# A change to a kernel

A Trainium2 kernel in raw Bass. Each change is traced through the code before it is run; then its result is given, and at the end why.

## The inputs

From the reference program:

~~~python
D_MODEL = 2048
BATCH = 1
SEQ = 512
DEPTH = 1
CHUNK = 64
Q_BLOCK = 128
N_MIXERS = 3
N_HEADS = 4
HEAD_DIM = 256
ATTN_WIDTH = N_HEADS * HEAD_DIM
DIFF_QK_DIM = HEAD_DIM // 2
D_FF = -(-8 * D_MODEL // (3 * 256)) * 256
RMS_EPS = 1e-6
DIFF_EPS = 1e-5
ALIBI_MAX_EXP = 8.0
HI = lax.Precision.HIGHEST
kernel_name = "chunk_causal_hybrid_fox_stickbreak_diffattn"
_drawn_inputs = setup_inputs
def setup_inputs(seed: int = 0) -> dict:
    key = jax.random.key(seed)
    keys = jax.random.split(key, 20)
    D, H, A = D_MODEL, N_HEADS, ATTN_WIDTH
    n_fox = len(range(0, DEPTH, N_MIXERS))
    n_sb = len(range(1, DEPTH, N_MIXERS))
    n_diff = len(range(2, DEPTH, N_MIXERS))
    def nrm(i, shape, scale):
        return jax.random.normal(keys[i], shape, jnp.float32) * scale
    return {
        "x": nrm(0, (BATCH, SEQ, D), 1.0),
        "norm_mix": 1.0 + nrm(1, (DEPTH, D), 0.02),
        "fox_w_in": nrm(2, (n_fox, D, 3 * A + H), D ** -0.5),
        "fox_b_f": 2.0 + nrm(3, (n_fox, H), 0.5),
        "fox_w_out": nrm(4, (n_fox, A, D), A ** -0.5),
        "sb_w_in": nrm(5, (n_sb, D, 3 * A), D ** -0.5),
        "sb_w_out": nrm(6, (n_sb, A, D), A ** -0.5),
        "diff_w_in": nrm(7, (n_diff, D, 3 * A), D ** -0.5),
        "diff_lambda_q1": nrm(8, (n_diff, DIFF_QK_DIM), 0.1),
        "diff_lambda_k1": nrm(9, (n_diff, DIFF_QK_DIM), 0.1),
        "diff_lambda_q2": nrm(10, (n_diff, DIFF_QK_DIM), 0.1),
        "diff_lambda_k2": nrm(11, (n_diff, DIFF_QK_DIM), 0.1),
        "diff_subln": 1.0 + nrm(12, (n_diff, HEAD_DIM), 0.02),
        "diff_w_out": nrm(13, (n_diff, A, D), A ** -0.5),
        "norm_ffn": 1.0 + nrm(14, (DEPTH, D), 0.02),
        "ffn_w_gate_up": nrm(15, (DEPTH, D, 2 * D_FF), D ** -0.5),
        "ffn_w_down": nrm(16, (DEPTH, D_FF, D), D_FF ** -0.5),
        "final_norm": 1.0 + nrm(17, (D,), 0.02),
    }
def setup_inputs(seed=0):
    import zlib
    import numpy as np
    out = dict(_drawn_inputs(seed))
    spreads = {}
    factors = {'norm_mix': 4.331, 'norm_ffn': 4.0, 'final_norm': 2.822}
    for name, (base, spread) in spreads.items():
        noise = np.random.default_rng([zlib.crc32(name.encode()), seed]).standard_normal(out[name].shape)
        drawn = base * np.exp(spread * noise) if base else spread * noise
        out[name] = __import__('jax').numpy.asarray(drawn.astype(out[name].dtype))
    for name, factor in factors.items():
        out[name] = (out[name] * factor).astype(out[name].dtype)
    return out
~~~

## The kernel

This version passes the check below. Parts that the changes do not touch are left out, as marked.

~~~python
from contextlib import ExitStack
import concourse.bass as bass
from concourse import mybir
F32 = mybir.dt.float32
F32R = mybir.dt.float32r
ALU = mybir.AluOpType
ACT = mybir.ActivationFunctionType
AX = mybir.AxisListType.X
P = 128
SLAB = 2048
RAW = 3
RING = 2
BANK = 512
RMS_EPS = 1e-6
FLT_MAX = 3.4028234e38
QK, VV = 4, 2
PER_HEAD = QK + VV
PASSES = ((0, 0), (0, 1), (1, 0))
class At:
    def __init__(self, off, per=0, i=0):
        assert per % (RAW * RING) == 0
        self.off, self.per, self.i = off, per, i
        self.raw, self.ring = off % RAW, off % RING
    def count(self, more=0):
        return self.per * self.i + (self.off + more)
    def landed(self):
        return (16 * (self.per // RAW)) * self.i + 16 * (self.off // RAW + 1)
    def plus(self, j):
        return At(self.off + j, self.per, self.i)
def fox_layer(nc, x, norm_mix, w_in, b_f, w_out, norm_ffn, w_gu, w_down, norm_out, out):
    _, S, D = x.shape
    H = b_f.shape[1]
    A = w_out.shape[1]
    HD = A // H
    F = w_down.shape[1]
    NT, ND = S // P, D // P
    NH = HD // P
    NK = A // P
    NC = D // BANK
    OWN = (3, 2)
    G = 4
    GROUPS = F // P // G
    FFN = 3 * G
    SCALE = HD ** -0.5
    FIRST_WO = PER_HEAD * H
    FIRST_FFN = FIRST_WO + 2 * NC
    SLABS = FIRST_FFN + FFN * GROUPS
    TRI = NT * (NT + 1) // 2 * P
# ... lines 49 to 53 left out
    PT_BANKS = len(pt_cols)
# ... lines 55 to 60 left out
    with ExitStack() as ctx:
        def sb(name, shape, dt=F32):
            return ctx.enter_context(nc.sbuf_tensor(name, shape, dt))
        def sem(name):
            return ctx.enter_context(nc.semaphore(name))
        def f32(ap):
            return ap.bitcast(F32)
        hT = [sb(f"hT_{n}", [P, ND, S], F32R) for n in ("hi", "lo")]
        split = [sb(f"split_{n}", [P, RING, SLAB], F32R) for n in ("hi", "lo")]
        raw = sb("raw", [P, RAW, SLAB])
        oT = [sb(f"oT_{n}", [P, NK, S], F32R) for n in ("hi", "lo")]
        tmp = sb("tmp", [P, 4, BANK])
        ident = sb("ident", [P, P])
        bound = sb("bound", [P, P])
        with nc.sbuf_tensor("xres", [P, NT, D], F32) as xres, nc.sbuf_tensor("gain", [P, D], F32) as gain:
# ... lines 76 to 98 left out
        ps = ctx.enter_context(nc.psum_tensor("ps", [P, 8, BANK], F32))
        PROJ = (0, 1)
        PVB = (2, 3)
        GATE = PVB[0]
        SC = (4, 5, 6, 7)
        YB = ((0, 1, 7, 4), (2, 3, 5, 6))
        GU = ((2, 3), (0, 1))
# ... lines 106 to 152 left out
        o_ready = sem("o_ready")
        y_done = sem("y_done")
        added = sem("added")
        silu_done = sem("silu_done")
        a_done = sem("a_done")
        a_hi = sem("a_hi")
        a_ready = sem("a_ready")
        block = ctx.enter_context(nc.Block())
        def tmp_row(tb):
            return tmp[:, :, :].rearrange("p a b -> p (a b)")[:, p_at[tb]:p_at[tb] + (tb + 1) * P]
        def pad(part):
            return oT[0][:, part * 4:(part + 1) * 4, :].rearrange("p a b -> p (a b)").rearrange(
                "p (k n) -> p k n", n=P)
        def own_chunks(norm, tb, q):
            return NT * sum(OWN[:norm]) + OWN[norm] * tb + q + 1
        def shared_chunks(norm, tb, q):
            return NT * (norm * NC - sum(OWN[:norm])) + (NC - OWN[norm]) * tb + q - OWN[norm] + 1
        def wait_normalised(eng, norm, tb, q):
            if q < OWN[norm]:
                eng.wait_ge(h_ready, own_chunks(norm, tb, q))
            else:
                eng.wait_ge(h_pool, shared_chunks(norm, tb, q))
        DOWN = [(cb, tb) for cb in range(NC) for tb in range(NT)]
        LAST_DOWN = DOWN[:NT * (NC - 2)] + [(2, 0), (2, 1), (3, 0), (3, 1), (2, 2), (3, 2), (2, 3), (3, 3)]
        def nth(cb, tb, last=True):
            return (LAST_DOWN if last else DOWN).index((cb, tb)) + 1
        def squared(cb, tb):
            return NT + NT * NC + nth(cb, tb)
        def weighed(cb, tb):
            return [at for at in LAST_DOWN if at[0] < NC - 1].index((cb, tb)) + 1
        def y(tb, cb):
            return xres[:, tb, cb * BANK:(cb + 1) * BANK]
        def turned(norm, tb, q):
            if norm == 0:
                return (PROJ + PVB if tb == 1 else SC)[q], (0, 0, 1, 3)[tb] * NC + q - NC + 1 if tb > 1 else 0
            return YB[0][q], NT * NC * norm + (tb - 1) * NC + q + 1 if tb else 0
        def wait_used(eng, at):
            n = at.off
            if n < FIRST_WO:
                eng.wait_ge(slab_used, at.per * at.i + (n + 1))
            elif n < FIRST_FFN:
                cb, second = divmod(n - FIRST_WO, 2)
                if second:
                    eng.wait_ge(y_done, NT * (cb + 1))
                else:
                    eng.wait_ge(slab_used, FIRST_WO + cb + 1)
            else:
                j = n - FIRST_FFN
                if j < 2 * G:
                    eng.wait_ge(slab_used, (2 * G) * at.i + (FIRST_WO + NC + j + 1))
                else:
                    eng.wait_ge(y_done, (NT * NC) * at.i + (NT * NC + NT * (j - 2 * G + 1)))
        def slab(parts, at, part, tile, cols):
            return parts[part][:, at.ring, tile * cols:(tile + 1) * cols]
        @block.sync
        def _(sp):
            def load(at, view, source, first=False):
                if not first:
                    sp.wait_ge(lo_ready, at.count(1 - RAW))
                sp.dma_start(view, source).then_inc(raw_in[at.raw], 16)
            def tile_of(at, cols):
                return raw[:, at.raw, :].rearrange("p (k n) -> p k n", n=cols)
            def load_head(h):
                at = At(0, PER_HEAD, h)
                for j in range(PER_HEAD):
                    a = at.plus(j)
                    col = h * HD + ((j // NH) * A + (j % NH) * P)
                    load(a, tile_of(a, P), w_in_v[:, :, bass.ds(col, P)],
                         first=isinstance(h, int) and j < RAW)
            for tb in range(NT):
                sp.dma_start(xres[:, tb, :], x_v[:, tb, :]).then_inc(x_in[tb], 16)
# ... lines 224 to 233 left out
            for j in range(2 * NC):
                a = At(FIRST_WO + j)
                cb, kt = j // 2, (j % 2) * (NK // 2)
                load(a, tile_of(a, BANK), w_out_v[:, kt:kt + NK // 2, cb * BANK:(cb + 1) * BANK])
            with sp.Fori(0, GROUPS) as g:
                at = At(FIRST_FFN, FFN, g)
                for j in range(2 * G):
# ... lines 241 to 245 left out
            for tb in range(NT):
                for q, ready, count in ((1, out_act, 1), (3, out_dve, 1), (0, out_dve, 2), (2, out_act, 2)):
                    sp.wait_ge(ready, 2 * tb + count)
                    sp.dma_start(out_v[:, tb, q * BANK:(q + 1) * BANK], y(tb, q)).then_inc(out_done, 16)
            sp.wait_ge(out_done, 16 * NT * NC)
        @block.gpsimd
        def _(pool):
# ... lines 253 to 260 left out
            for part in range(2):
                nc.gpsimd.memset(oT[0][:, part * 4:(part + 1) * 4, :].bitcast(F32), 0.0).then_inc(const_set, 1)
            nc.gpsimd.affine_select(out=bound[:], in_=bound[:], compare_op=ALU.is_ge, fill=-FLT_MAX, base=0,
                                    pattern=[[-1, P]], channel_multiplier=1).then_inc(const_set, 1)
# ... lines 265 to 267 left out
            def step(ins):
                nonlocal steps
                steps += 1
                ins.then_inc(var_step, 1)
                pool.wait_ge(var_step, steps)
# ... lines 273 to 309 left out
        CONSTS = 10
        @block.scalar
        def _(act):
            def split_hi(at, first=False):
                act.wait_ge(raw_in[at.raw], at.landed())
                if not first:
                    wait_used(act, at.plus(-RING))
                nc.scalar.activation(split[0][:, at.ring, :], raw[:, at.raw, :], ACT.Copy).then_inc(hi_ready, 1)
            def take_hT(norm, tb, chunks=range(NC)):
                for q in chunks:
                    act.wait_ge(h_turned, 4 * NT * norm + 4 * tb + q + 1)
                    nc.scalar.activation(hT[0][:, 4 * q:4 * q + 4, tb * P:(tb + 1) * P],
                                         ps[:, turned(norm, tb, q)[0], :].rearrange("p (c t) -> p c t", t=P),
                                         ACT.Copy).then_inc(hT_hi, 1)
            def scale(norm, tb):
                act.wait_ge(rstd_ready, NT * norm + tb + 1)
                for q in range(OWN[norm], NC):
                    if tb:
                        act.wait_ge(h_turned, 4 * NT * norm + 4 * tb + q - 3)
                    nc.scalar.activation(tmp[:, q, :], y(tb, q), ACT.Copy,
                                         scale=rstd[:, tb:tb + 1]).then_inc(scaled, 1)
            def softmax(h):
                for tb in range(NT):
                    act.wait_ge(max_ready, NT * h + (tb + 1))
                    nc.scalar.activation(tmp_row(tb), ps[:, SC[tb], 0:(tb + 1) * P], ACT.Exp,
                                         bias=negmax[:, tb:tb + 1],
                                         accum_out=rowsum[:, tb:tb + 1]).then_inc(exp_done, 1)
            def take_v(h):
                for b in range(2):
                    act.wait_ge(vt_done, 2 * h + (b + 1))
                    nc.scalar.activation(v[0][:, 2 * b:2 * b + 2, :],
                                         ps[:, PVB[b], :].rearrange("p (t d) -> p t d", d=HD),
                                         ACT.Copy).then_inc(v_hi, 1)
            def take_pT(h):
                for b in range(PT_BANKS):
                    act.wait_ge(pt_done, PT_BANKS * h + (b + 1))
                    nc.scalar.activation(pT[0][:, b * BANK:b * BANK + pt_cols[b]], ps[:, SC[b], 0:pt_cols[b]],
                                         ACT.Copy).then_inc(pt_hi, 1)
            def take_o(h):
                for d in range(NH):
                    act.wait_ge(pv_done, NH * h + (d + 1))
                    nc.scalar.activation(oT[0][:, h * NH + d, :], ps[:, PVB[d], :], ACT.Copy).then_inc(o_hi, 1)
            def take_qk(h, at, j):
                wait_used(act, at.plus(j))
                nc.scalar.activation(qk[j // NH][0][:, j % NH, :], ps[:, PROJ[j % 2], :], ACT.Copy,
                                     scale=SCALE if j < NH else 1.0).then_inc(qk_hi, 1)
            def head(at, h, before=None):
                fresh = before is None
# ... lines 358 to 368 left out
                take_qk(h, at, 2)
                split_hi(at.plus(4))
                if not fresh:
                    take_o(before)
                take_qk(h, at, 3)
                split_hi(at.plus(5))
                for j in range(VV):
                    wait_used(act, at.plus(QK + j))
                    nc.scalar.activation(vT[:, j, :], ps[:, PROJ[j % 2], :], ACT.Copy).then_inc(v_taken, 1)
                    if j == 0:
                        split_hi(at.plus(6))
            def square_x(tb):
                act.wait_ge(x_in[tb], 16)
                if tb >= 2:
                    act.wait_ge(sq_done, tb - 1)
                nc.scalar.activation(oT[1][:, NC * (tb % 2):NC * (tb % 2) + NC, :],
                                     xres[:, tb, :].rearrange("p (c n) -> p c n", n=BANK),
                                     ACT.Square, accum_out=sumsq[:, tb, 0:1]).then_inc(sq_done, 1)
            square_x(0)
            scale(0, 0)
            take_hT(0, 0, range(0, NC // 2))
            square_x(1)
# ... lines 391 to 393 left out
            for r in range(4):
                nc.scalar.activation(pad(0)[:, :, r::32], wf[:], ACT.Copy).then_inc(pad_hi, 1)
            scale(0, 1)
            take_hT(0, 1)
            square_x(2)
            square_x(3)
            scale(0, 2)
            split_hi(At(0), first=True)
            take_hT(0, 2)
            scale(0, 3)
            take_hT(0, 3)
            split_hi(At(1), first=True)
            act.wait_ge(gate_v, 1)
            nc.scalar.activation(tmp[:, 1, :], tmp[:, 0, :], ACT.Abs).then_inc(gate_s, 1)
            act.wait_ge(gate_s, 1)
            nc.scalar.activation(tmp[:, 2, :], tmp[:, 1, :], ACT.Exp, scale=-1.0).then_inc(gate_s, 1)
            act.wait_ge(gate_s, 2)
            nc.scalar.activation(tmp[:, 3, :], tmp[:, 2, :], ACT.Ln, bias=1.0).then_inc(gate_s, 1)
            head(At(0, PER_HEAD, 0), 0)
            with act.Fori(1, H) as h:
                head(At(0, PER_HEAD, h), h, before=h - 1)
            wo = At(FIRST_WO)
            split_hi(wo.plus(1))
            softmax(H - 1)
            take_v(H - 1)
            take_pT(H - 1)
            take_o(H - 1)
            act.wait_ge(pv_done, NH * H)
            act.wait_ge(pt_ready, PT_BANKS * H)
            for cb in range(NC):
                act.dma_start(xres[:, :, cb * BANK:(cb + 1) * BANK],
                              x_v[:, :, cb * BANK:(cb + 1) * BANK]).then_inc(x_in[cb], 16)
            act.dma_start(gain[:], norm_ffn.rearrange("a d -> (a d)").partition_broadcast(P)).then_inc(gain_in, 16)
            def square(count, cb, tb, scratch):
                act.wait_ge(added, count)
                nc.scalar.activation(ps[:, scratch, :], y(tb, cb),
                                     ACT.Square, accum_out=sumsq[:, tb, cb:cb + 1]).then_inc(sq_done, 1)
            split_hi(wo.plus(2))
            for cb in range(NC - 1):
                for tb in range(NT):
                    square(NT * cb + tb + 1, cb, tb, YB[cb % 2][tb])
                split_hi(wo.plus(2 * cb + 3))
                if cb < NC - 2:
                    split_hi(wo.plus(2 * cb + 4))
            last = NC - 1
            for tb in range(NT):
                if tb == NT - 1:
                    split_hi(wo.plus(2 * NC))
                square(NT * last + tb + 1, last, tb, YB[last % 2][tb])
                if tb:
                    take_hT(1, tb - 1)
                scale(1, tb)
            split_hi(wo.plus(2 * NC + 1))
            take_hT(1, NT - 1)
            wait_normalised(act, 1, NT - 1, OWN[1] - 1)
            wait_normalised(act, 1, NT - 1, NC - 1)
            act.dma_start(gain[:], norm_out.partition_broadcast(P)).then_inc(gain_in, 16)
            def finish(tb):
                act.wait_ge(rstd_ready, NT * 2 + tb + 1)
                for cb in (1, 2):
                    act.wait_ge(weighted, weighed(cb, tb))
                    nc.scalar.activation(y(tb, cb), y(tb, cb), ACT.Copy,
                                         scale=rstd[:, tb:tb + 1]).then_inc(out_act, 1)
            def ffn(g, last=False):
                at = At(FIRST_FFN, FFN, g)
                for f in range(G):
                    wait_used(act, at.plus(2 * f))
                    nc.scalar.activation(tmp[:, f % 2, :], ps[:, GU[f % 2][0], :], ACT.Silu).then_inc(silu_done, 1)
                    split_hi(at.plus(2 * f + 2))
                    act.wait_ge(a_done, G * g + (f + 1))
                    nc.scalar.activation(oT[0][:, f, :], tmp[:, 2 + f % 2, :], ACT.Copy).then_inc(a_hi, 1)
                    split_hi(at.plus(2 * f + 3))
                if not last:
                    for cb in range(NC):
                        split_hi(at.plus(2 * G + 2 + cb))
                    return
                for cb, tb in LAST_DOWN:
                    if cb < NC - 2 and tb == 0:
                        split_hi(at.plus(2 * G + 2 + cb))
                    if cb:
                        act.wait_ge(sq_done, squared(cb - 1, tb))
                    square(NT * NC * GROUPS + nth(cb, tb), cb, tb, tb)
                    if cb == NC - 1:
                        finish(tb)
            with act.Fori(0, GROUPS - 1) as g:
                ffn(g)
            ffn(GROUPS - 1, last=True)
        @block.vector
        def _(dve):
            def split_lo(at):
                dve.wait_ge(hi_ready, at.count(1))
                nc.vector.tensor_tensor(split[1][:, at.ring, :], raw[:, at.raw, :],
                                        f32(split[0][:, at.ring, :]), ALU.subtract).then_inc(lo_ready, 1)
            def take_hT(norm, tb):
                for q in range(4):
                    n = 4 * NT * norm + 4 * tb + q
                    dve.wait_ge(hT_hi, n + 1)
                    nc.vector.tensor_tensor(hT[1][:, 4 * q:4 * q + 4, tb * P:(tb + 1) * P],
                                            ps[:, turned(norm, tb, q)[0], :].rearrange("p (c t) -> p c t", t=P),
                                            f32(hT[0][:, 4 * q:4 * q + 4, tb * P:(tb + 1) * P]),
                                            ALU.subtract).then_inc(hT_done, 1)
            def normalise(norm, tb):
                dve.wait_ge(rstd_ready, NT * norm + tb + 1)
                if tb == 0:
                    dve.wait_ge(gain_in, 16 * (norm + 1))
                for q in range(OWN[norm]):
                    if tb:
                        dve.wait_ge(h_turned, 4 * NT * norm + 4 * tb + q - 3)
                    nc.vector.scalar_tensor_tensor(tmp[:, q, :], y(tb, q),
                                                   rstd[:, tb:tb + 1], gain[:, q * BANK:(q + 1) * BANK],
                                                   ALU.mult, ALU.mult).then_inc(h_ready, 1)
            def softmax(h):
                for tb in range(NT):
                    dve.wait_ge(s_done, NT * h + (tb + 1))
                    diag = ps[:, SC[tb], tb * P:(tb + 1) * P]
                    nc.vector.tensor_tensor(diag, diag, bound[:], ALU.min).then_inc(masked, 1)
                    dve.wait_ge(masked, NT * h + (tb + 1))
                    nc.vector.reduce_max(negmax[:, tb:tb + 1], ps[:, SC[tb], 0:(tb + 1) * P], AX,
                                         negate=True).then_inc(max_ready, 1)
                for tb in range(NT):
                    dve.wait_ge(exp_done, NT * h + (tb + 1))
# ... lines 515 to 518 left out
            def take_v(h):
                for b in range(2):
                    dve.wait_ge(v_hi, 2 * h + (b + 1))
                    nc.vector.tensor_tensor(v[1][:, 2 * b:2 * b + 2, :],
                                            ps[:, PVB[b], :].rearrange("p (t d) -> p t d", d=HD),
                                            f32(v[0][:, 2 * b:2 * b + 2, :]), ALU.subtract).then_inc(v_ready, 1)
            def take_pT(h):
                for b in range(PT_BANKS):
                    at = slice(b * BANK, b * BANK + pt_cols[b])
                    dve.wait_ge(pt_hi, PT_BANKS * h + (b + 1))
                    nc.vector.tensor_tensor(pT[1][:, at], ps[:, SC[b], 0:pt_cols[b]], f32(pT[0][:, at]),
                                            ALU.subtract).then_inc(pt_ready, 1)
            def take_o(h):
                for d in range(NH):
                    dve.wait_ge(o_hi, NH * h + (d + 1))
                    nc.vector.tensor_tensor(oT[1][:, h * NH + d, :], ps[:, PVB[d], :],
                                            f32(oT[0][:, h * NH + d, :]), ALU.subtract).then_inc(o_ready, 1)
            def take_qk(h, j):
                dve.wait_ge(qk_hi, QK * h + (j + 1))
                hi, lo = (part[:, j % NH, :] for part in qk[j // NH])
                nc.vector.scalar_tensor_tensor(lo, ps[:, PROJ[j % 2], :], SCALE if j < NH else 1.0, f32(hi),
                                               ALU.mult, ALU.subtract).then_inc(qk_done, 1)
# ... lines 541 to 579 left out
            nc.vector.tensor_scalar(row_of[:, 6:8], row_of[:, 2:4], -1.0, None, ALU.mult).then_inc(stat, 1)
            nc.vector.tensor_tensor(row_of[:, 4:5], row_of[:, 0:1], row_of[:, 1:2], ALU.add).then_inc(stat, 1)
            nc.vector.tensor_tensor(row_of[:, 5:6], row_of[:, 2:3], row_of[:, 3:4], ALU.add).then_inc(stat, 1)
            z, soft, logs, cum, mixed = tmp[:, 0, :], tmp[:, 3, :], tmp[:, 1, :], tmp[:, 2, :], tmp[:, 3, :]
            dve.wait_ge(bf_in, 16)
            nc.vector.tensor_tensor(bf_all[:], bf_all[:], head_of[:], ALU.mult).then_inc(stat, 1)
# ... lines 586 to 588 left out
            dve.wait_ge(f_done, 1)
            nc.vector.tensor_scalar(z, ps[:, GATE, :], bf[:, 0:1], None, ALU.add).then_inc(gate_v, 1)
            dve.wait_ge(gate_s, 3)
            nc.vector.scalar_tensor_tensor(logs, z, 0.0, soft, ALU.min, ALU.subtract).then_inc(gate_v, 1)
            dve.wait_ge(gate_v, 2)
            nc.vector.memset(z, 1.0).then_inc(gate_v, 1)
            dve.wait_ge(gate_v, 3)
            nc.vector.tensor_tensor_scan(cum, z, logs, 0.0, ALU.mult, ALU.add).then_inc(gate_v, 1)
            dve.wait_ge(gate_v, 4)
            nc.vector.tensor_copy(decay_h[:], cum).then_inc(gate_v, 1)
# ... lines 599 to 601 left out
            nc.vector.tensor_scalar(mixed, f32(decay_h[:]), row_of[:, 0:1], row_of[:, 5:6], ALU.mult,
                                    ALU.add).then_inc(gate_v, 1)
            nc.vector.tensor_scalar(z, f32(decay_h[:]), row_of[:, 6:7], row_of[:, 4:5], ALU.mult,
                                    ALU.add).then_inc(gate_v, 1)
            dve.wait_ge(gate_v, 8)
            nc.vector.scalar_tensor_tensor(decay_t[:], logs, row_of[:, 1:2], mixed, ALU.mult,
                                           ALU.add).then_inc(gate_v, 1)
            nc.vector.scalar_tensor_tensor(decay_s[:], logs, row_of[:, 7:8], z, ALU.mult,
                                           ALU.add).then_inc(gate_v, 1)
            dve.wait_ge(gate_v, 10)
            head(At(0, PER_HEAD, 0), 0, head_of[:, 0:1])
            with dve.Fori(1, H) as h:
                head(At(0, PER_HEAD, h), h, head_of[:, bass.ds(h, 1)], before=h - 1)
            wo = At(FIRST_WO)
            split_lo(wo.plus(1))
            softmax(H - 1)
            take_v(H - 1)
            take_pT(H - 1)
            take_o(H - 1)
            def add(count, cb, bank, tb):
                dve.wait_ge(y_done, count)
                part = y(tb, cb)
                nc.vector.tensor_tensor(part, ps[:, bank, :], part, ALU.add).then_inc(added, 1)
            split_lo(wo.plus(2))
            for cb in range(NC - 1):
                dve.wait_ge(x_in[cb], 32)
                for tb in range(NT):
                    add(NT * cb + tb + 1, cb, YB[cb % 2][tb], tb)
                split_lo(wo.plus(2 * cb + 3))
                if cb < NC - 2:
                    split_lo(wo.plus(2 * cb + 4))
            cb = NC - 1
            dve.wait_ge(x_in[cb], 32)
            for tb in range(NT):
                if tb == NT - 1:
                    split_lo(wo.plus(2 * NC))
                add(NT * cb + tb + 1, cb, YB[cb % 2][tb], tb)
                if tb == NT - 1:
                    normalise(1, tb)
                if tb:
                    take_hT(1, tb - 1)
                if tb < NT - 1:
                    normalise(1, tb)
            split_lo(wo.plus(2 * NC + 1))
            take_hT(1, NT - 1)
            def finish(tb):
                dve.wait_ge(rstd_ready, NT * 2 + tb + 1)
                dve.wait_ge(gain_in, 16 * 3)
                nc.vector.scalar_tensor_tensor(y(tb, NC - 1), y(tb, NC - 1), rstd[:, tb:tb + 1],
                                               gain[:, (NC - 1) * BANK:NC * BANK],
                                               ALU.mult, ALU.mult).then_inc(out_dve, 1)
                dve.wait_ge(weighted, tb + 1)
                nc.vector.tensor_scalar(y(tb, 0), y(tb, 0), rstd[:, tb:tb + 1], None,
                                        ALU.mult).then_inc(out_dve, 1)
            def ffn(g, last=False):
                at = At(FIRST_FFN, FFN, g)
                for f in range(G):
                    split_lo(at.plus(2 * f + 2))
                    dve.wait_ge(silu_done, G * g + (f + 1))
                    wait_used(dve, at.plus(2 * f + 1))
                    a = tmp[:, 2 + f % 2, :]
                    nc.vector.tensor_tensor(a, ps[:, GU[f % 2][1], :], tmp[:, f % 2, :],
                                            ALU.mult).then_inc(a_done, 1)
                    dve.wait_ge(a_hi, G * g + (f + 1))
                    nc.vector.tensor_tensor(oT[1][:, f, :], a, f32(oT[0][:, f, :]),
                                            ALU.subtract).then_inc(a_ready, 1)
                    split_lo(at.plus(2 * f + 3))
                for cb, tb in LAST_DOWN if last else DOWN:
                    add((NT * NC) * g + (NT * NC + nth(cb, tb, last)), cb, SC[tb], tb)
                    if last and cb == NC - 1:
                        finish(tb)
                    if tb == NT - 1 and not (last and cb >= NC - 2):
                        split_lo(at.plus(2 * G + 2 + cb))
            with dve.Fori(0, GROUPS - 1) as g:
                ffn(g)
            ffn(GROUPS - 1, last=True)
        @block.tensor
        def _(pe):
            def products(bank, stationary, moving, tiles, first=True, last=True):
                for t in tiles:
                    for sp, mp in PASSES:
                        ins = nc.tensor.matmul(bank, stationary(sp, t), moving(mp, t),
                                               start=first and t == tiles[0] and (sp, mp) == PASSES[0],
                                               stop=last and t == tiles[-1] and (sp, mp) == PASSES[-1])
                return ins
            def turn(norm, tb):
                for q in range(4):
                    bank, used = turned(norm, tb, q)
                    wait_normalised(pe, norm, tb, q)
                    if used:
                        pe.wait_ge(hT_done, used)
                    for c in range(4):
                        ins = nc.tensor.transpose(ps[:, bank, c * P:(c + 1) * P],
                                                  tmp[:, q, c * P:(c + 1) * P], ident[:])
                    ins.then_inc(h_turned, 1)
            ALL = slice(0, S)
            EARLY, LATE = slice(0, S // 2), slice(S // 2, S)
            def project(at, bank, tokens=ALL, tiles=range(ND)):
                pe.wait_ge(lo_ready, at.count(1))
                return products(ps[:, bank, tokens], lambda part, k: slab(split, at, part, k, P),
                                lambda part, k: hT[part][:, k, tokens], tiles, first=tiles[0] == 0,
                                last=tiles[-1] == ND - 1)
            def scores(h):
                pe.wait_ge(decay_ready, h + 1)
                pe.wait_ge(qk_done, QK * h + QK)
                for tb in range(NT):
                    t, keys = slice(tb * P, (tb + 1) * P), (tb + 1) * P
                    bank = ps[:, SC[tb], 0:keys]
                    products(bank, lambda part, d: qk[0][part][:, d, t], lambda part, d: qk[1][part][:, d, 0:keys],
                             range(NH), last=False)
                    nc.tensor.matmul(bank, decay_t[:, t], decay_h[:, 0:keys], start=False,
                                     stop=True).then_inc(s_done, 1)
            def turn_v(h):
                pe.wait_ge(v_taken, VV * h + VV)
                for b in range(2):
                    for tb in (2 * b, 2 * b + 1):
                        for d in range(NH):
                            col = (tb % 2) * HD + d * P
                            ins = nc.tensor.transpose(ps[:, PVB[b], col:col + P], vT[:, d, tb * P:(tb + 1) * P],
                                                      ident[:])
                    ins.then_inc(vt_done, 1)
            def turn_p(h):
                pe.wait_ge(p_ready, NT * h + NT)
                for b in range(PT_BANKS):
                    for s in (s for s in pt_at if pt_at[s][0] == b):
                        for tb in range(s, NT):
                            col = pt_at[s][1] + (tb - s) * P
                            ins = nc.tensor.transpose(ps[:, SC[b], col:col + P],
                                                      tmp_row(tb)[:, s * P:(s + 1) * P], ident[:])
                    ins.then_inc(pt_done, 1)
            def weigh_v(h):
                pe.wait_ge(v_ready, 2 * h + 2)
                for n, s in enumerate(pt_at):
                    b, col = pt_at[s]
                    pe.wait_ge(pt_ready, PT_BANKS * h + (b + 1))
                    for d in range(NH):
                        ins = products(ps[:, PVB[d], s * P:S], lambda part, k: v[part][:, k, d * P:(d + 1) * P],
                                       lambda part, k: pT[part][:, b * BANK + col:b * BANK + col + S - k * P],
                                       [s], first=n == 0, last=n == NT - 1)
                        if n == NT - 1:
                            ins.then_inc(pv_done, 1)
            def head(at, h, before=None):
                fresh = before is None
                if not fresh:
                    scores(before)
                    pe.wait_ge(v_taken, VV * h - 1)
                    project(at, PROJ[0]).then_inc(slab_used, 1)
                    turn_v(before)
                    project(at.plus(1), PROJ[1]).then_inc(slab_used, 1)
                    turn_p(before)
                pe.wait_ge(qk_done, QK * h + 1)
                project(at.plus(2), PROJ[0]).then_inc(slab_used, 1)
                if not fresh:
                    weigh_v(before)
                for j in range(3, PER_HEAD):
                    pe.wait_ge(qk_done, QK * h + (j - 1))
                    project(at.plus(j), PROJ[j % 2]).then_inc(slab_used, 1)
            def stay_warm(n):
                for _ in range(n):
                    ins = nc.tensor.matmul(ps[:, PROJ[0], :], warm[:, 0:P], warm, start=True, stop=True)
                ins.then_inc(warmed, 1)
            padded = [pad(0), pad(1)]
            def gate(tokens, tiles):
                return products(ps[:, GATE, tokens], lambda part, k: padded[part][:, k, :],
                                lambda part, k: hT[part][:, k, tokens], tiles, first=tiles[0] == 0,
                                last=tiles[-1] == ND - 1)
# ... lines 768 to 779 left out
            gate(EARLY, range(12, ND))
            project(first, PROJ[0], EARLY, range(0, 8))
            turn(0, 3)
            project(first, PROJ[0], EARLY, range(8, ND))
            pe.wait_ge(hT_done, 4 * NT)
            gate(LATE, range(ND)).then_inc(f_done, 1)
            project(first, PROJ[0], LATE).then_inc(slab_used, 1)
            project(first.plus(1), PROJ[1]).then_inc(slab_used, 1)
            head(At(0, PER_HEAD, 0), 0)
            with pe.Fori(1, H) as h:
                head(At(0, PER_HEAD, h), h, before=h - 1)
            wo = At(FIRST_WO)
            def mix(cb, tb, tiles, first=False, last=False):
                at = wo.plus(2 * cb)
                return products(ps[:, YB[cb % 2][tb], :], lambda part, k: oT[part][:, k, tb * P:(tb + 1) * P],
                                lambda part, k: slab(split, at.plus(k // 4), part, k % 4, BANK),
                                tiles, first=first, last=last)
            h = H - 1
            scores(h)
            pe.wait_ge(v_taken, VV * H)
            pe.wait_ge(lo_ready, wo.count(2))
            pe.wait_ge(o_ready, NH * h)
            early, late = range(0, NH * h), range(NH * h, NK)
            mix(0, 0, early, first=True)
            mix(0, 1, early, first=True)
            turn_v(h)
            turn_p(h)
            mix(0, 2, early, first=True)
            weigh_v(h)
            mix(0, 3, early[:4], first=True).then_inc(slab_used, 1)
            mix(0, 3, early[4:])
            pe.wait_ge(o_ready, NH * H)
            for tb in range(NT):
                ins = mix(0, tb, late, last=True)
                ins.then_inc(y_done, 1)
            def half(cb, part, tb):
                pe.wait_ge(lo_ready, wo.plus(2 * cb + part).count(1))
                if part == 0 and cb >= 2:
                    pe.wait_ge(sq_done, NT + NT * (cb - 2) + tb + 1)
                ins = mix(cb, tb, range(4 * part, 4 * part + 4), first=part == 0, last=part == 1)
                if part == 1:
                    ins.then_inc(y_done, 1)
                elif tb == NT - 1:
                    ins.then_inc(slab_used, 1)
            for cb in range(1, NC - 1):
                for part in range(2):
                    for tb in range(NT):
                        half(cb, part, tb)
            for tb, part in ((0, 0), (1, 0), (0, 1), (1, 1), (2, 0), (2, 1), (3, 0), (3, 1)):
                if part == 1 and tb == 2:
                    turn(1, 0)
                half(NC - 1, part, tb)
                if part == 1 and tb == 2:
                    turn(1, 1)
            turn(1, 2)
            def ffn(g, first=False, last=False):
                at = At(FIRST_FFN, FFN, g)
                if first:
                    pe.wait_ge(hT_done, 4 * NT + 4 * (NT // 2))
                    project(at, 2, EARLY)
                    turn(1, 3)
                    project(at.plus(1), 3, EARLY)
                    pe.wait_ge(hT_done, 4 * NT * 2)
                    project(at, 2, LATE).then_inc(slab_used, 1)
                    project(at.plus(1), 3, LATE).then_inc(slab_used, 1)
                for f in range(1 if first else 0, G):
                    if f >= 2:
                        pe.wait_ge(a_ready, G * g + (f - 1))
                    for up in range(2):
                        project(at.plus(2 * f + up), GU[f % 2][up]).then_inc(slab_used, 1)
                def down(cb, tb, tiles, first=True, last=True):
                    a = at.plus(2 * G + cb)
                    return products(ps[:, SC[tb], :], lambda part, k: oT[part][:, k, tb * P:(tb + 1) * P],
                                    lambda part, k: slab(split, a, part, k, BANK), tiles, first=first, last=last)
                def bank_free(cb, tb):
                    before = NT * NC + nth(cb - 1, tb, last) if cb else nth(NC - 1, tb, last=False)
                    pe.wait_ge(added, (NT * NC) * g + before)
                pe.wait_ge(a_ready, G * g + (G - 1))
                pe.wait_ge(lo_ready, at.plus(2 * G).count(1))
                for tb in range(2):
                    bank_free(0, tb)
                    down(0, tb, range(G - 1), last=False)
                pe.wait_ge(a_ready, G * g + G)
                for tb in range(2):
                    down(0, tb, [G - 1], first=False).then_inc(y_done, 1)
                for cb, tb in (LAST_DOWN if last else DOWN)[2:]:
                    pe.wait_ge(lo_ready, at.plus(2 * G + cb).count(1))
                    bank_free(cb, tb)
                    down(cb, tb, range(G)).then_inc(y_done, 1)
            ffn(0, first=True)
            with pe.Fori(1, GROUPS - 1) as g:
                ffn(g)
            ffn(GROUPS - 1, last=True)
_INS = ["x", "norm_mix", "fox_w_in", "fox_b_f", "fox_w_out", "norm_ffn", "ffn_w_gate_up", "ffn_w_down", "final_norm"]
def kernel(**inputs):
    import numpy as _np
    import concourse.bacc as _bacc
    from concourse import mybir as _mybir
    from concourse.bass_utils import run_bass_kernel_spmd as _run
    nc = _bacc.Bacc("TRN2", target_bir_lowering=False, num_devices=1)
    arrays, args = {}, []
    for name in _INS:
        a = _np.ascontiguousarray(inputs[name])
        arrays[f"in_{name}_dram"] = a
        args.append(nc.dram_tensor(f"in_{name}_dram", a.shape, _mybir.dt.from_np(a.dtype), kind="ExternalInput").ap())
    shape = tuple(inputs["x"].shape)
    args.append(nc.dram_tensor("out_0_dram", shape, _mybir.dt.float32, kind="ExternalOutput").ap())
    fox_layer(nc, *args)
    r = _run(nc, [arrays], core_ids=[0])
    return r.results[0]["out_0_dram"]
~~~

## The check

Each version is built for the chip and then run in the instruction-level simulator with its race detector on. The run must end, and the outputs must be finite and agree with the reference within bounds. A version can fail by a data race, a semaphore race, a deadlock, NaN or inf, wrong values, a read of memory that it has not written, or a refusal by the build. The simulator fills memory that was never written with NaN and refuses most reads of bytes that still belong to an earlier tile. The race detector takes semaphore waits and drains, with what follows from them, as order. Queue order serves between TensorE's matmuls and transposes, except in the row-tile case below; on another engine it does not order a compute instruction's write after an earlier compute instruction's read, whatever the distance. It also counts as data races, when nothing orders them, two engines on one PSUM bank and 32-partition quadrant, reads included; two matmuls from different row tiles of one tiling mode into one bank and quadrant; and two Pool instructions in which different Q7 cores both read or both write the same 16 partitions, the cores being counted from each operand's start partition. A wait on an engine's compute instruction covers its earlier compute instructions. Most reads of SBUF or PSUM bytes last written under another tensor's name are refused, padding included.

## Change 1, to the kernel above

~~~diff
--- before.py
+++ after.py
@@ -176,6 +176,14 @@
         LAST_DOWN = DOWN[:NT * (NC - 2)] + [(2, 0), (2, 1), (3, 0), (3, 1), (2, 2), (3, 2), (2, 3), (3, 3)]
         def nth(cb, tb, last=True):
             return (LAST_DOWN if last else DOWN).index((cb, tb)) + 1
+        def down_bank(cb, tb, last):
+            return (PROJ + PVB)[tb] if last and cb == NC - 1 else SC[tb]
+        def finish_before(cb, tb, finish):
+            at = LAST_DOWN.index((cb, tb))
+            if at and LAST_DOWN[at - 1][0] == NC - 1:
+                finish(LAST_DOWN[at - 1][1])
+            if at == len(LAST_DOWN) - 1:
+                finish(tb)
         def squared(cb, tb):
             return NT + NT * NC + nth(cb, tb)
         def weighed(cb, tb):
@@ -426,12 +434,12 @@
             act.dma_start(gain[:], norm_ffn.rearrange("a d -> (a d)").partition_broadcast(P)).then_inc(gain_in, 16)
             def square(count, cb, tb, scratch):
                 act.wait_ge(added, count)
-                nc.scalar.activation(ps[:, scratch, :], y(tb, cb),
+                nc.scalar.activation(scratch, y(tb, cb),
                                      ACT.Square, accum_out=sumsq[:, tb, cb:cb + 1]).then_inc(sq_done, 1)
             split_hi(wo.plus(2))
             for cb in range(NC - 1):
                 for tb in range(NT):
-                    square(NT * cb + tb + 1, cb, tb, YB[cb % 2][tb])
+                    square(NT * cb + tb + 1, cb, tb, ps[:, YB[cb % 2][tb], :])
                 split_hi(wo.plus(2 * cb + 3))
                 if cb < NC - 2:
                     split_hi(wo.plus(2 * cb + 4))
@@ -439,11 +447,14 @@
             for tb in range(NT):
                 if tb == NT - 1:
                     split_hi(wo.plus(2 * NC))
-                square(NT * last + tb + 1, last, tb, YB[last % 2][tb])
+                square(NT * last + tb + 1, last, tb, ps[:, YB[last % 2][tb], :])
+                if tb == NT - 1:
+                    split_hi(wo.plus(2 * NC + 1))
+                    scale(1, tb)
                 if tb:
                     take_hT(1, tb - 1)
-                scale(1, tb)
-            split_hi(wo.plus(2 * NC + 1))
+                if tb < NT - 1:
+                    scale(1, tb)
             take_hT(1, NT - 1)
             wait_normalised(act, 1, NT - 1, OWN[1] - 1)
             wait_normalised(act, 1, NT - 1, NC - 1)
@@ -472,9 +483,8 @@
                         split_hi(at.plus(2 * G + 2 + cb))
                     if cb:
                         act.wait_ge(sq_done, squared(cb - 1, tb))
-                    square(NT * NC * GROUPS + nth(cb, tb), cb, tb, tb)
-                    if cb == NC - 1:
-                        finish(tb)
+                    square(NT * NC * GROUPS + nth(cb, tb), cb, tb, tmp[:, tb, :])
+                    finish_before(cb, tb, finish)
             with act.Fori(0, GROUPS - 1) as g:
                 ffn(g)
             ffn(GROUPS - 1, last=True)
@@ -638,11 +648,11 @@
                 add(NT * cb + tb + 1, cb, YB[cb % 2][tb], tb)
                 if tb == NT - 1:
                     normalise(1, tb)
+                    split_lo(wo.plus(2 * NC + 1))
                 if tb:
                     take_hT(1, tb - 1)
                 if tb < NT - 1:
                     normalise(1, tb)
-            split_lo(wo.plus(2 * NC + 1))
             take_hT(1, NT - 1)
             def finish(tb):
                 dve.wait_ge(rstd_ready, NT * 2 + tb + 1)
@@ -667,9 +677,9 @@
                                             ALU.subtract).then_inc(a_ready, 1)
                     split_lo(at.plus(2 * f + 3))
                 for cb, tb in LAST_DOWN if last else DOWN:
-                    add((NT * NC) * g + (NT * NC + nth(cb, tb, last)), cb, SC[tb], tb)
-                    if last and cb == NC - 1:
-                        finish(tb)
+                    add((NT * NC) * g + (NT * NC + nth(cb, tb, last)), cb, down_bank(cb, tb, last), tb)
+                    if last:
+                        finish_before(cb, tb, finish)
                     if tb == NT - 1 and not (last and cb >= NC - 2):
                         split_lo(at.plus(2 * G + 2 + cb))
             with dve.Fori(0, GROUPS - 1) as g:
@@ -837,8 +847,9 @@
                 if first:
                     pe.wait_ge(hT_done, 4 * NT + 4 * (NT // 2))
                     project(at, 2, EARLY)
+                    project(at.plus(1), 3, EARLY, range(0, ND // 2))
                     turn(1, 3)
-                    project(at.plus(1), 3, EARLY)
+                    project(at.plus(1), 3, EARLY, range(ND // 2, ND))
                     pe.wait_ge(hT_done, 4 * NT * 2)
                     project(at, 2, LATE).then_inc(slab_used, 1)
                     project(at.plus(1), 3, LATE).then_inc(slab_used, 1)
@@ -847,10 +858,10 @@
                         pe.wait_ge(a_ready, G * g + (f - 1))
                     for up in range(2):
                         project(at.plus(2 * f + up), GU[f % 2][up]).then_inc(slab_used, 1)
-                def down(cb, tb, tiles, first=True, last=True):
+                def down(cb, tb, tiles, start=True, stop=True):
                     a = at.plus(2 * G + cb)
-                    return products(ps[:, SC[tb], :], lambda part, k: oT[part][:, k, tb * P:(tb + 1) * P],
-                                    lambda part, k: slab(split, a, part, k, BANK), tiles, first=first, last=last)
+                    return products(ps[:, down_bank(cb, tb, last), :], lambda part, k: oT[part][:, k, tb * P:(tb + 1) * P],
+                                    lambda part, k: slab(split, a, part, k, BANK), tiles, first=start, last=stop)
                 def bank_free(cb, tb):
                     before = NT * NC + nth(cb - 1, tb, last) if cb else nth(NC - 1, tb, last=False)
                     pe.wait_ge(added, (NT * NC) * g + before)
@@ -858,13 +869,14 @@
                 pe.wait_ge(lo_ready, at.plus(2 * G).count(1))
                 for tb in range(2):
                     bank_free(0, tb)
-                    down(0, tb, range(G - 1), last=False)
+                    down(0, tb, range(G - 1), stop=False)
                 pe.wait_ge(a_ready, G * g + G)
                 for tb in range(2):
-                    down(0, tb, [G - 1], first=False).then_inc(y_done, 1)
+                    down(0, tb, [G - 1], start=False).then_inc(y_done, 1)
                 for cb, tb in (LAST_DOWN if last else DOWN)[2:]:
                     pe.wait_ge(lo_ready, at.plus(2 * G + cb).count(1))
-                    bank_free(cb, tb)
+                    if not (last and cb == NC - 1):
+                        bank_free(cb, tb)
                     down(cb, tb, range(G)).then_inc(y_done, 1)
             ffn(0, first=True)
             with pe.Fori(1, GROUPS - 1) as g:
~~~

### Trace

1. The diff, hunk by hunk.
   - `down_bank` maps the last group's cb=3 to banks `(0,1,2,3)[tb]`, and otherwise to `SC[tb]`. `finish_before` delays `finish`.
   - `square` takes a destination operand instead of a bank number. The mix-phase calls pass the same PSUM banks as before.
   - ACT, mix tail, tb=3: `split_hi(wo.plus(2*NC+1))` and `scale(1,3)` move ahead of `take_hT(1,2)`.
   - ACT, last group: squares write `tmp[:, tb, :]` instead of banks 0..3, and `finish` goes through `finish_before`.
   - DVE, mix tail: `split_lo(wo.plus(2*NC+1))` moves ahead of `take_hT(1,2)`.
   - DVE, last group: `add` reads `down_bank`, and `finish` is delayed.
   - PE: half of the `at.plus(1)` EARLY projection runs before `turn(1,3)`. `down` renames its flags and uses `down_bank`. `bank_free` is dropped for cb=3 of the last group.

2. Names. Inside PE `ffn`, `down(cb, tb, tiles, start=True, stop=True)` no longer shadows `last`, so `down_bank(cb, tb, last)` sees the parameter of `ffn`. The callers pass `stop=False` and `start=False` under the new names. DVE `ffn` has its own `last`. On ACT the helper runs only past the `return` for non-last groups. No stale name remains.

3. `finish_before`, by hand. `LAST_DOWN` indices 8..15 are (2,0),(2,1),(3,0),(3,1),(2,2),(3,2),(2,3),(3,3). At 11 the previous entry is (3,0), giving finish(0); at 12, finish(1). At 13 the previous entry is (2,2), so nothing runs. At 14, finish(2). At 15 the previous entry is (2,3), and the final test gives finish(3). Each runs once in ascending tb, so the stores' waits `2 * tb + count` keep their meaning.

4. Can the delayed `finish` deadlock? DVE finish(0) now follows add(3,1) and waits for `rstd_ready` 9. That needs square(3,0), index 10, which ACT issues before its own finish(0). DVE finish(1) follows add(2,2), while ACT finish(1) follows square(2,2), which needs that add; the add is issued before DVE's wait. finish(2) follows index 14 the same way. The Pool lines that make rstd and `weighted` are left out. In the old order finish(tb) blocked ACT right after square(3,tb), so Pool could already reach these values with no later square. The new order gives it squares sooner, never later. No cycle appears.

5. Banks 0..3 for cb=3 in the last group. Is a reader still there when PE writes without `bank_free`? Gate and up products use `GU`: f=2 in banks 2,3 and f=3 in banks 0,1. ACT reads the gate bank in Silu, then `silu_done`. DVE reads the up bank after that, and then gives `a_ready`. PE waits `a_ready` at `G * g + G` before any cb=3 product, so f=0..3 are all covered. The old ACT scratch writes to banks 0..3 are gone, which matters, since they would have collided here. `finish` touches no PSUM. Each of these banks gets one cb=3 group, started with `start=True`, and DVE reads it after its `y_done`. Closed by that `a_ready` wait.

6. Did the dropped `bank_free(3, tb)` carry anything else? It covered the SC bank that cb=3 no longer writes. Slabs are still guarded by `lo_ready` at `at.plus(2 * G + cb)`. For (2,2) and (2,3), `bank_free(2, tb)` waits for the add of (1,tb), the last reader of that bank. PE still increments `y_done` in `LAST_DOWN` order, and DVE waits 1..16 beyond the base, in order.

7. Squares into `tmp[:, tb, :]`. Is somebody still using those bytes? `tmp[0..1]` hold Silu outputs, read by DVE before `a_done`. `tmp[2..3]` hold `a`, read by ACT's copy (`a_hi`) and by DVE's subtract, which waits on `a_hi`. Square(0,0) waits for `added` at `NT*NC*GROUPS + 1`, a DVE increment after all those subtracts; a wait on an engine's compute instruction covers its earlier compute instructions. So ACT's own copy read is ordered too, through `a_hi` and DVE, not by queue order alone. Between squares, cb=1 on tb waits `squared(0, tb)` = 4+16+nth before overwriting the same tile, and likewise cb=2 and 3. Different tb use different tiles. The operand is 512 fp32 in SBUF, which ScalarE may write. Whether Pool uses `tmp` this late is in left-out lines; the printed consumers of `weighted` all use `y`.

8. Mix tail on ACT. `split_hi` of slab FIRST_FFN+1 calls `wait_used` with n = FIRST_WO+7: cb=3, second=1, so `y_done` 16. The preceding square(3,3) waits `added` 16, which already follows `y_done` 16. Its load waits `lo_ready` FIRST_FFN−1, reached well before. The splits keep their order, so the `hi_ready` and `lo_ready` counts hold.

9. `scale(1,3)` ahead of `take_hT(1,2)`: does it wait on itself? It waits for `h_turned` 16+12+q−3, so 27 and 28 for q=2,3: chunks of `turn(1,2)`. That turn waits `hT_done` 20+q+1, which is `take_hT(1,1)`, done by ACT and DVE at tb=2. Its tmp chunks come from `normalise(1,2)` and `scale(1,2)`, also issued at tb=2. Nothing depends on `take_hT(1,2)`. The same waits free tmp tiles 2 and 3 before overwriting: they cover PE's reads.

10. DVE in the tail: split_lo(FIRST_FFN), add(3,3), normalise(1,3), split_lo(FIRST_FFN+1), take_hT(1,2). normalise needs rstd from square(3,3) and `turn(1,2)`, and both come first. `split_lo` needs the `hi_ready` that ACT gives before `scale(1,3)`. `take_hT(1,2)` then needs ACT's copy, which follows `scale(1,3)`. No wait points backward.

11. PE at the first FFN group now needs `lo_ready` FIRST_FFN+2 before `turn(1,3)`. Step 10 shows DVE reaches it without `turn(1,3)`. That turn then needs `hT_done` 25+q from `take_hT(1,2)` and the tmp chunks of normalise and scale (1,3), all reachable. Had `split_lo` stayed after `take_hT(1,2)`, the wait would only be longer.

12. Bank 3 written before `turn(1,3)`: earlier users are DVE's add(3,1) and ACT's square scratch at tb=1. PE's `hT_done` 24 follows `take_hT(1,1)` at tb=2 on both engines, so both are covered. The group is split 0..7 and 8..15: start only on tile 0, stop only on tile 15. The transposes between go to banks 0,1,7,4. The Trainium skill's PSUM page says `first_mm` clears bits in its own bank only, so bank 3's sum survives. LATE's start on bank 3 follows the complete EARLY group and uses other columns.

13. Weighing: no fault was found. The riskiest new access is PE writing banks 0..3 for cb=3 with no `bank_free`, closed by `pe.wait_ge(a_ready, G * g + G)` together with the move of the squares to `tmp`. Next is the earlier `lo_ready` demand before `turn(1,3)`, closed because the splits do not need `turn(1,3)`. What remains is Pool's left-out lines. The forecast is a pass.

Verdict before the run: it passes the check (chance of passing: 90 in 100).

### Result

The version passed the check.

## Why change 1 passed

A near version deadlocked:

~~~text
DeadlockException: Deadlock detected!
simulate(): machine quiescent with 40 timeline(s) still parked — deadlock:
  core 0 I-1635: parked on SemWait { wait: SyncWait { sync_type: semaphore, id: 118, ant_name: Some("rstd_ready"), wait_mode: sem_ge_imm, wait_value: Some(12), wait_reg: None }, receive_overhead_ns: 11 }
  core 0 I-247: parked on SemWait { wait: SyncWait { sync_type: semaphore, id: 123, ant_name: Some("out_act"), wait_mode: sem_ge_imm, wait_value: Some(1), wait_reg: None }, receive_overhead_ns: 0 }
[cut]
~~~

From that version to this one:

~~~diff
--- before.py
+++ after.py
@@ -181,5 +181,5 @@
         def finish_before(cb, tb, finish):
             at = LAST_DOWN.index((cb, tb))
-            if LAST_DOWN[at - 1][0] == NC - 1:
+            if at and LAST_DOWN[at - 1][0] == NC - 1:
                 finish(LAST_DOWN[at - 1][1])
             if at == len(LAST_DOWN) - 1:
@@ -449,8 +449,11 @@
                     split_hi(wo.plus(2 * NC))
                 square(NT * last + tb + 1, last, tb, ps[:, YB[last % 2][tb], :])
+                if tb == NT - 1:
+                    split_hi(wo.plus(2 * NC + 1))
+                    scale(1, tb)
                 if tb:
                     take_hT(1, tb - 1)
-                scale(1, tb)
-            split_hi(wo.plus(2 * NC + 1))
+                if tb < NT - 1:
+                    scale(1, tb)
             take_hT(1, NT - 1)
             wait_normalised(act, 1, NT - 1, OWN[1] - 1)
@@ -646,9 +649,9 @@
                 if tb == NT - 1:
                     normalise(1, tb)
+                    split_lo(wo.plus(2 * NC + 1))
                 if tb:
                     take_hT(1, tb - 1)
                 if tb < NT - 1:
                     normalise(1, tb)
-            split_lo(wo.plus(2 * NC + 1))
             take_hT(1, NT - 1)
             def finish(tb):
@@ -845,6 +848,7 @@
                     pe.wait_ge(hT_done, 4 * NT + 4 * (NT // 2))
                     project(at, 2, EARLY)
+                    project(at.plus(1), 3, EARLY, range(0, ND // 2))
                     turn(1, 3)
-                    project(at.plus(1), 3, EARLY)
+                    project(at.plus(1), 3, EARLY, range(ND // 2, ND))
                     pe.wait_ge(hT_done, 4 * NT * 2)
                     project(at, 2, LATE).then_inc(slab_used, 1)
~~~

The riskiest spot is the delayed `finish`: each call must follow the last-group square that feeds its `rstd_ready` count. In `finish_before`, `LAST_DOWN[at - 1]` at index 0 is Python's wrap to the last entry, (3,3), whose cb equals `NC - 1`. `if at and LAST_DOWN[at - 1][0] == NC - 1:` stops that.

The near version lacks `at and`. Both ACT and DVE would call `finish(3)` at (0,0), and its first line waits `rstd_ready` for `NT * 2 + tb + 1` = 4*2+3+1 = 12. That is the value in the message, at I-1635; the engine is not named, so either is possible. An engine stopped there leaves the later squares and adds undone, and the sums behind the last rstd counts need them. The other line shown waits for `out_act` 1, the first store's `2 * tb + count` with tb 0; `finish` alone gives `out_act`. The code that increments `rstd_ready` is left out, so that link is likely, not printed.

The rule is Python's: a negative index wraps. With the guard, the finishes run at indices 11, 12, 14 and 15. The other hunks between the two versions only reorder work; there the near version keeps the order of the kernel before change 1, which passed, so they do not explain this wait.

The trace in hindsight. The outcome followed from sound steps, with one gap. Step 3 decided it: its calls at indices 11, 12, 14 and 15 recount correctly, and step 4 puts each behind its square. Step 3 never wrote out index 0, where only `at and` prevents an early `finish(3)`; that is the near version's fault. Step 4 rests on left-out Pool lines for rstd and `weighted`, step 7 on Pool's late use of `tmp`; step 8's load for the second FFN slab also sits in partly left-out lines. The pass settles in the simulator that these waits are met and that the checker saw no conflict on `tmp` or banks 0 to 3. It settles nothing about the chip.

To carry over. When a change delays an action by looking at the previous entry of an order list, run the first entry by hand: without a guard, index 0 minus 1 wraps to the last entry and can place a wait ahead of the work that satisfies it.
